# Trunk with convolution, gated recurrence, forgetting attention and feed-forward layers

A Trainium2 kernel in Tile, and a series of changes to it. Each change is traced through the code, then its result is given.

The activations stay resident in SBUF as `xT`, and each layer normalises them, runs a feed-forward block in `CHUNKS`, then `mix` (a convolution, the `hgrn` recurrence and attention) and then a second feed-forward block in `CHUNKS`. Most dense products are three `F32R` matmuls over high and low parts from `mm3`, and `halved` computes its gate and up projections from seven block products per pair of feature blocks. The two `hgrn` generators advance in turn; each takes a scan over chunks for the states and a seven-level loop for the scores inside a chunk. PSUM banks come from one pool with tags "mm", "sc", "pt" and "po" holding 3, 2, 2 and 1 slots. Tile inserts the semaphores from the tile accesses, and `add_manual_dep` keeps the activation tables in order.

## The inputs

The reference program's inputs, by name, type and shape:

~~~text
x: float32 [1, 512, 1024]
ffn1_norm: float32 [2, 1024]
ffn1_w_in: float32 [2, 1024, 5632]
ffn1_w_out: float32 [2, 2816, 1024]
mix_norm: float32 [2, 1024]
w_mix_in: float32 [2, 1024, 3336]
conv_w: float32 [2, 3, 256]
hgrn_lb_logits: float32 [2, 256]
hgrn_out_gain: float32 [2, 64]
fox_q_gain: float32 [2, 64]
fox_k_gain: float32 [2, 64]
fox_f_bias: float32 [2, 8]
w_mix_out: float32 [2, 1024, 1024]
ffn2_norm: float32 [2, 1024]
ffn2_w_in: float32 [2, 1024, 5632]
ffn2_w_out: float32 [2, 2816, 1024]
~~~

## The kernel

This version passes the check below. Parts that the changes do not touch are left out, as marked.

~~~python
from contextlib import ExitStack
import concourse.bass as bass
import concourse.tile as tile
from concourse import mybir
from concourse._compat import with_exitstack
from concourse.masks import make_identity
F32 = mybir.dt.float32
F32R = mybir.dt.float32r
BF16 = mybir.dt.bfloat16
U8 = mybir.dt.uint8
I32 = mybir.dt.int32
AF = mybir.ActivationFunctionType
ALU = mybir.AluOpType
AX = mybir.AxisListType
LNEXP = "natural_log_exp_and_others"
SILU = "silu_and_others"
NOSYNC = mybir.DependencyInfo(mybir.DependencyClass.NoSync, mybir.DependencyReason.DATA)
BANKS = {"mm": 3, "sc": 2, "pt": 2, "po": 1}
LOOK, LAG = 3, 1
P = 128
T = 512
D = 1024
DEPTH = 2
KD = D // P
FF = 2816
NFF = FF // P
CHUNKS = ((0, 8), (8, 8), (16, 6))
SKEW_HELD, SKEW_MOVING = 16, 48
EPS = 1e-6
CH = 64
NCH = T // CH
HD = 64
NH = 8
C_X, C_B, C_C, H_Q, H_F, H_I, H_G = (256 * i for i in range(7))
F_Q, F_K, F_V, F_F = 1792, 2304, 2816, 3328
class Trunk:
    def __init__(self, ctx, tc):
# ... lines 38 to 40 left out
        self.const = ctx.enter_context(tc.tile_pool(name="const", bufs=1))
        self.res = ctx.enter_context(tc.tile_pool(name="res", bufs=1))
        self.wp = ctx.enter_context(tc.tile_pool(name="wp", bufs=1))
        self.ps = ctx.enter_context(
            tc.tile_pool(name="ps", bufs=1, space=bass.MemoryType.PSUM)
        )
        self.ident = self.const.tile([P, P], F32, tag="ident", name="ident")
        make_identity(nc, self.ident)
        self.ones_mean = self.const.tile([P, P], F32, tag="ones_mean", name="ones_mean")
        nc.vector.memset(self.ones_mean, 1.0 / D)
        self.epsc = self.const.tile([P, 1], F32, tag="epsc", name="epsc")
        nc.vector.memset(self.epsc, EPS)
        self.xT = self.res.tile([P, KD, T], F32, tag="xT", name="xT")
# ... lines 54 to 58 left out
    def build_consts(self, scratch):
        nc = self.nc
        c = self.const
        self.ones_r = c.tile([1, P], F32, tag="ones_r", name="ones_r")
        nc.vector.memset(self.ones_r, 1.0)
        self.ones_blk = c.tile([P, P], F32, tag="ones_blk", name="ones_blk")
# ... lines 65 to 67 left out
        self.heads2 = c.tile([P, 2], F32, tag="heads2", name="heads2")
# ... lines 69 to 71 left out
        self.smask = c.tile([P, T], F32, tag="smask", name="smask")
        nc.vector.memset(self.smask, 1.0)
        nc.vector.memset(self.smask.rearrange("p (c t) -> p c t", t=CH)[:, :, 0:1], 0.0)
        self.identb = c.tile([P, P], BF16, tag="identb", name="identb")
        nc.vector.tensor_copy(self.identb, self.ident)
        self.utri = c.tile([P, T], F32R, tag="utri", name="utri")
        self.maskb = c.tile([P, P], BF16, tag="maskb", name="maskb")
        self.lmask = c.tile([P, 6, P], U8, tag="lmask", name="lmask")
# ... lines 80 to 105 left out
    def n(self, s):
        self.uid += 1
        return f"{s}_{self.uid}"
    def bank(self, tag):
        return self.ps.tile([P, T], F32, tag=tag, name=self.n(tag), bufs=BANKS[tag])
    def next4(self):
        self.ntog += 1
        return [self.bank(t) for t in (("mm", "mm", "mm", "po"), ("sc", "sc", "pt", "pt"))[self.ntog % 2]]
    def table(self, name):
        p = self.nc.scalar.preload_act_table_set(name)
        for user in self.tab_users:
            self.tc.add_manual_dep(p.ins, user, NOSYNC, reason="table order")
        self.tab_users = []
        self.tab = p.ins.name
    def act(self, out, in_, func, **kw):
        i = self.nc.scalar.activation(out, in_, func, **kw)
        if self.tab is not None:
            self.tc.add_manual_dep(i.ins, self.tab, NOSYNC, reason="table order")
        self.tab_users.append(i.ins.name)
    def follow(self, engine, i):
        if engine in self.chain:
            self.tc.add_manual_dep(i.ins, self.chain[engine], NOSYNC, reason="opening order")
        self.chain[engine] = i.ins.name
    def granule(self, parts, kk, ahead=True, skew=0):
        nc = self.nc
        c = sum(ap.shape[1] for ap in parts)
        st = self.wp.tile([P, 1024], F32, tag="st", name=self.n("st"), bufs=2)
# ... lines 133 to 142 left out
    def parted(self, src, pieces=1, skew=0):
        nc = self.nc
        n = src.shape[1]
        hl = self.wp.tile([P, 2 * 1024 + 64], F32R, tag="hl", name=self.n("hl"), bufs=3)
        hh, ll = (hl[:, a + skew : a + skew + n] for a in (0, 1024))
        w = n // pieces
        for c in range(0, n, w):
            hi, lo = hh[:, c : c + w], ll[:, c : c + w]
            a = nc.scalar.copy(hi, src[:, c : c + w])
            b = nc.vector.tensor_sub(lo, src[:, c : c + w], hi)
            if pieces > 1:
                self.follow("a", a)
                self.follow("v", b)
        return hh, ll
    def mm3(self, acc, ah, al, bh, bl, first, last):
        nc = self.nc
        nc.tensor.matmul(acc, ah, bh, start=first, stop=False, skip_group_check=True)
        nc.tensor.matmul(acc, ah, bl, start=False, stop=False, skip_group_check=True)
        nc.tensor.matmul(acc, al, bh, start=False, stop=last, skip_group_check=True)
    def stream(self, *args, **kw):
        for _ in self.stream_steps(*args, **kw):
            pass
    def stream_steps(self, jobs, parts_of, act, nk, mid=None, pre=None):
        k = 0
        while k < nk:
            kk = min(2, nk - k)
            if callable(mid) and k == nk - 2:
                mid()
            if pre is not None:
# ... lines 172 to 194 left out
    def xact(self, k):
        return self.xh[k], self.xl[k]
    def begin_norm(self, gain_ap):
        nc = self.nc
        self.gain = self.const.tile([P, KD], F32, tag="gain", name=self.n("gain"), bufs=2)
        nc.sync.dma_start(self.gain, gain_ap.rearrange("(k p) -> p k", p=P))
        self.sqacc = None
    def norm_part(self, j, pool, xj=None, part=None):
# ... lines 203 to 205 left out
        if part != 1:
            x2 = self.res.tile([P, 2, T], F32R, tag=f"x{j}", name=self.n("x2"))
# ... lines 208 to 217 left out
        if j == 0:
            self.sqacc = self.res.tile([P, T], F32, tag="sqa", name=self.n("sqa"))
            nc.scalar.activation(self.sqacc, xj, AF.Square)
        else:
            sq = pool.tile([P, T], F32, tag=self.tt, name=self.n("sq"), bufs=self.tb)
            nc.scalar.activation(sq, xj, AF.Square)
            nc.vector.tensor_add(self.sqacc, self.sqacc, sq)
    def rsqrt(self, out, v, r, t):
        nc = self.nc
        nc.scalar.activation(t, r, AF.Square)
        nc.vector.scalar_tensor_tensor(out=t, in0=v, scalar=EPS, in1=t, op0=ALU.add, op1=ALU.mult)
        nc.vector.tensor_scalar(t, t, scalar1=-0.5, scalar2=1.5, op0=ALU.mult, op1=ALU.add)
        nc.vector.tensor_mul(out, r, t)
    def end_norm(self, bank, pool):
        nc = self.nc
        nc.tensor.matmul(bank, self.ones_mean, self.sqacc, start=True, stop=True)
        r = pool.tile([P, T], F32, tag=self.tt, name=self.n("nr"), bufs=self.tb)
        t = pool.tile([P, T], F32, tag=self.tt, name=self.n("nt"), bufs=self.tb)
        self.table(LNEXP)
        self.act(r, bank, AF.Ln, bias=self.epsc)
        self.act(r, r, AF.Exp, scale=-0.5)
        self.inv = self.res.tile([P, T], F32, tag="inv", name=self.n("inv"))
        self.rsqrt(self.inv, bank, r, t)
    def ffn(self, w_in, w_out, next_gain, covered, begin=None, out=None):
        nc = self.nc
        tc = self.tc
        with tc.tile_pool(name=self.n("ffn"), bufs=1) as fp:
# ... lines 245 to 247 left out
            for f0, nf in CHUNKS:
                self.hh = [
                    fp.tile([P, 2, T], F32R, tag=f"hh{q}", name=self.n("hh")) for q in range(nf // 2)
                ]
                self.hl = [
                    fp.tile([P, 2, T], F32R, tag=f"hl{q}", name=self.n("hl")) for q in range(nf // 2)
# ... lines 254 to 267 left out
                    def parts(k, kk, dg=dg):
                        r = slice((f0 + k) * P, (f0 + k + kk) * P)
                        return [w_out[r, dg * 512 : (dg + 1) * 512]]
# ... lines 271 to 296 left out
    def cover(self, fp, w_in, covered, begin, then):
# ... lines 298 to 300 left out
        for f in range(0, covered, 2):
            banks = self.next4()
            def parts(k, kk, f=f):
                r = slice(k * P, (k + kk) * P)
                return [w_in[r, f * P : (f + 2) * P], w_in[r, FF + f * P : FF + (f + 2) * P]]
            opening = f == 0
            def norm():
                self.end_norm(self.bank("pt" if self.ntog % 2 == 0 else "po"), fp)
                self.xparts = self.halves_of_x(fp)
                for _ in range(2 if begin is not None else 7):
                    next(self.xparts)
# ... lines 312 to 317 left out
            if opening and begin is not None:
                nt = iter(["xh4", "xl4", "xh5", "xl5", "xh6", "xl6", "hh2", "hl2", "hh3", "hl3"])
                self.build_consts(lambda dt: fp.tile([P, T], dt, tag=next(nt), name=self.n("c")))
# ... lines 321 to 329 left out
            def finish(f=f, banks=banks):
                for i in range(2):
                    self.finish(fp, f, i, banks[2 * i], banks[2 * i + 1])
# ... lines 333 to 335 left out
    def finish(self, fp, f, i, pg, pu):
        nc = self.nc
        gi = fp.tile([P, T], F32, tag="g1", name=self.n("gi"), bufs=2)
        ui = fp.tile([P, T], F32, tag="u2", name=self.n("ui"), bufs=2)
        nc.vector.tensor_mul(gi, pg, self.inv)
        nc.vector.tensor_mul(ui, pu, self.inv)
        self.act(gi, gi, AF.Silu)
        nc.vector.tensor_mul(ui, gi, ui)
        hh, hl = self.hh[f // 2][:, i, :], self.hl[f // 2][:, i, :]
        nc.scalar.copy(hh, ui)
        nc.vector.tensor_sub(hl, ui, hh)
    def halves_of_x(self, fp):
        nc = self.nc
        H = T // 2
        xn = []
        for q in range(4):
            xq = fp.tile([P, 2, T], F32, tag=("hh2", "hl2", "hh3", "hl3")[q], name=self.n("xn"))
            for i in range(2):
                k = 2 * q + i
                nc.vector.scalar_tensor_tensor(
                    out=xq[:, i, :], in0=self.xT[:, k, :], scalar=self.gain[:, k : k + 1],
                    in1=self.inv, op0=ALU.mult, op1=ALU.mult,
                )
            xn.append(xq)
        quarter = lambda a, b: [xn[2 * a + i][:, :, b * H : (b + 1) * H] for i in range(2)]
        both = lambda t: [t[:, 2 * i : 2 * i + 2, :] for i in range(2)]
        def minus(out, a, b):
            for o, u, v in zip(out, a, b):
                nc.vector.tensor_sub(o, u, v)
            return out
        self.xc = {}
        def part(name, src):
            c = len(self.xc)
            hi, lo = (
                fp.tile([P, 4, H], F32R, tag=f"x{w}{c}", name=self.n("xc")) for w in "hl"
            )
            for h, l, u in zip(both(hi), both(lo), src):
                nc.scalar.copy(h, u)
                nc.vector.tensor_sub(l, u, h)
            self.xc[name] = hi, lo
        b11, b12, b21, b22 = (quarter(a, b) for a in range(2) for b in range(2))
        yield part("P1", b11)
        yield part("P2", b21)
        t1 = both(fp.tile([P, 4, H], F32, tag="S", name=self.n("T"), bufs=3))
        minus(t1, b12, b11)
        t2 = minus(b11, b22, t1)
        yield part("P6", t2)
        yield part("P5", t1)
        yield part("P7", minus(b12, b22, b12))
        yield part("P3", b22)
        yield part("P4", minus(b21, b21, t2))
    def halved(self, fp, w_in, fa, fb, f0):
        nc = self.nc
        H = T // 2
        ORDER = ("P1", "P2", "P6", "P5", "P7", "P3", "P4")
        steps = [(f, p) for f in range(fa, fb, 2) for p in ORDER]
        raw, sums, parts = {}, {}, {}
        def load(f):
            for q in range(4):
                t = self.res.tile(
                    [P, 4, 2 * P], F32, tag=f"x{4 * ((f - fa) // 2 % 2) + q}", name=self.n("w")
                )
                c = (q // 2) * FF + f * P
                nc.sync.dma_start(
                    t,
                    w_in[(q % 2) * 512 : (q % 2) * 512 + 512, c : c + 2 * P].rearrange(
                        "(k p) c -> p k c", p=P
                    ),
                )
                raw[f, q] = t
        def combine(f, name):
            a11, a12, a21, a22 = (raw[f, q] for q in range(4))
            s = lambda i: sums[f, i]
            t = s(2) if name == 4 else fp.tile([P, 4, 2 * P], F32, tag="S", name=self.n("S"), bufs=3)
            a, b, op = {
                1: lambda: (a21, a22, ALU.add),
                2: lambda: (s(1), a11, ALU.subtract),
                3: lambda: (a11, a21, ALU.subtract),
                4: lambda: (a12, s(2), ALU.subtract),
            }[name]()
            nc.vector.tensor_tensor(t, a, b, op=op)
            sums[f, name] = t
        def prepare(f, p):
            a11, a12, a21, a22 = (raw[f, q] for q in range(4))
            if p in ("P7", "P3"):
                combine(f, 3 if p == "P7" else 4)
            src = {
                "P1": a11, "P2": a12, "P6": sums.get((f, 2)), "P5": sums.get((f, 1)),
                "P7": sums.get((f, 3)), "P3": sums.get((f, 4)), "P4": a22,
            }[p]
            hi, lo = self.parted(src.rearrange("p k c -> p (k c)"), skew=SKEW_HELD)
            parts[f, p] = [a.rearrange("p (k c) -> p k c", k=4) for a in (hi, lo)]
        def product(f, p, bank, first, last):
            hi, lo = parts.pop((f, p))
            xh, xl = self.xc[p]
            for i in range(2):
                acc, c = bank[:, i * H : (i + 1) * H], slice(i * P, (i + 1) * P)
                for k in range(4):
                    self.mm3(
                        acc, hi[:, k, c], lo[:, k, c], xh[:, k, :], xl[:, k, :],
                        first and i == 0 and k == 0, last and i == 1 and k == 3,
                    )
        tmp = lambda tag: fp.tile([P, T], F32, tag=tag, name=self.n(tag), bufs=2)
        LEAD = 2
        load(fa)
        for f, p in steps[:LEAD]:
            prepare(f, p)
        yield
        for n, (f, p) in enumerate(steps):
            if p == "P1" and f == fa:
                combine(f, 1)
                combine(f, 2)
            if n + LEAD < len(steps):
                prepare(*steps[n + LEAD])
            if f + 2 < fb:
                if p == "P1":
                    load(f + 2)
                elif p in ("P7", "P3"):
                    combine(f + 2, 1 if p == "P7" else 2)
            if p == "P1":
                self.ntog += 1
                a, b, c = (
                    self.bank(t) for t in (("mm", "mm", "mm"), ("sc", "sc", "pt"))[self.ntog % 2]
                )
            product(
                f, p, {"P2": c, "P5": b, "P3": b}.get(p, a), p in ("P1", "P2", "P5"),
                p in ("P2", "P3", "P4"),
            )
            if p == "P1":
                g1 = tmp("g1")
                nc.scalar.copy(g1, a)
            elif p == "P2":
                nc.vector.tensor_add(g1, g1, c)
                self.act(g1, g1, AF.Silu)
            elif p == "P6":
                g2 = tmp("g2")
                nc.scalar.copy(g2, a)
            elif p == "P5":
                u2 = tmp("u2")
                nc.scalar.copy(u2, b)
            elif p == "P7":
                nc.vector.tensor_add(u2, u2, a)
            elif p == "P3":
                nc.vector.tensor_add(g2, g2, b)
                self.act(g2, g2, AF.Silu)
            else:
                q = (f - f0) // 2
                pair = lambda t: t.rearrange("p (i t) -> p i t", i=2)
                y = fp.tile([P, 2, T], F32, tag="S", name=self.n("y"), bufs=3)
                nc.vector.tensor_mul(y[:, :, H:], pair(g2), pair(u2))
                nc.vector.tensor_mul(y[:, :, :H], pair(g1), pair(a))
                nc.scalar.copy(self.hh[q], y)
                nc.vector.tensor_sub(self.hl[q], y, self.hh[q])
            yield
    def lower_bounds(self, logits):
        nc = self.nc
        with self.tc.tile_pool(name="lbt", bufs=1) as tp:
            lg = tp.tile([P, DEPTH, 2], F32, tag="lg", name="lg")
            nc.sync.dma_start(lg, logits.rearrange("l (r p) -> p l r", p=P))
            m = tp.tile([P, 2], F32, tag="m", name="m")
# ... lines 496 to 498 left out
            e = tp.tile([P, DEPTH, 2], F32, tag="e", name="e")
# ... lines 500 to 502 left out
            s = tp.tile([P, 2], F32, tag="s", name="s")
# ... lines 504 to 509 left out
            self.lb = self.const.tile([P, DEPTH, 2], F32, tag="lb", name="lb")
            self.lb1 = self.const.tile([P, DEPTH, 2], F32, tag="lb1", name="lb1")
            cum = tp.tile([P, 2], F32, tag="cum", name="cum")
            nc.vector.tensor_copy(cum, e[:, 0, :])
            for l in range(DEPTH):
                if l:
                    nc.vector.tensor_add(cum, cum, e[:, l, :])
                d = tp.tile([P, 2], F32, tag="d", name="d", bufs=2)
# ... lines 518 to 525 left out
            one = tp.tile([P, DEPTH, 2], F32, tag="one", name="one")
# ... lines 527 to 534 left out
    def mix(self, l, w, w_out, conv_w, out_gain, q_gain, k_gain, f_bias, next_gain):
        nc, tc = self.nc, self.tc
        FM2 = [slice(0, P), slice(P, 2 * P)]
        TOK = [slice(c, c + P) for c in (0, 128, 256, 384)]
        with tc.tile_pool(name=self.n("mix"), bufs=1) as mp:
            col = lambda name, n: mp.tile([P, n], F32, tag=name, name=self.n(name))
            pair = lambda p, tag, dt=F32: [
                p.tile([P, T], dt, tag=f"{tag}{i}", name=self.n(tag)) for i in range(2)
            ]
            self.yh = pair(mp, "cyh", F32R) + [None, None]
            self.yl = [None] * 4
            self.mp = mp
            og, qkg, fb, cw = col("og", 1), col("qkg", 1), col("fb", NH), col("cw", 6)
            as_col = lambda v: v.rearrange("(p o) -> p o", o=1)
            for h in range(2):
                nc.gpsimd.dma_start(og[64 * h : 64 * h + 64, :], as_col(out_gain))
            nc.gpsimd.dma_start(qkg[:64, :], as_col(q_gain))
            nc.gpsimd.dma_start(qkg[64:, :], as_col(k_gain))
            nc.vector.tensor_scalar(qkg[:64, :], qkg[:64, :], scalar1=HD**-0.5, scalar2=None, op0=ALU.mult)
            nc.gpsimd.dma_start(fb, f_bias.partition_broadcast(P))
            for i in range(3):
                nc.gpsimd.dma_start(
                    cw[:, 2 * i : 2 * i + 2], conv_w[i].rearrange("(c p) -> p c", p=P)
                )
            def cols(*spans):
                return lambda k, kk: [w[k * P : (k + kk) * P, a : a + n] for a, n in spans]
            def features_steps(spans, banks, mid=None):
                bs = [self.bank(t) for t in banks]
                yield from self.stream_steps(
                    [(b, c, None) for b, c in zip(bs, FM2)], cols(*spans), self.xact, KD, mid
                )
                return bs
            def features(*args):
                g = features_steps(*args)
                while True:
                    try:
                        next(g)
                    except StopIteration as e:
                        return e.value
            def tokens(a, banks=("mm", "mm")):
                bs = [self.bank(t) for t in banks]
                jobs = []
                for i in range(4):
                    acc = bs[i // 2][:, 256 * (i % 2) : 256 * (i % 2) + 256]
                    jobs.append((acc, slice(0, 256), TOK[i]) + ((False,) if i % 2 else ()))
                yield from self.stream_steps(jobs, cols((a, 256)), self.xact, KD)
                return bs
            with tc.tile_pool(name=self.n("hg"), bufs=1) as hp:
# ... lines 583 to 594 left out
                self.table(LNEXP)
                ib = self.bank("pt")
                for i in range(4):
                    nc.tensor.matmul(
                        ib[:, i : i + 1], inv[0:1, TOK[i]], self.ones_r[0:1, 0:1],
                        start=True, stop=True,
                    )
                self.invc, self.inv2 = col("invc", 4), col("inv2", 4)
                nc.vector.tensor_copy(self.invc, ib[:, 0:4])
                nc.vector.scalar_tensor_tensor(
                    out=self.inv2, in0=self.invc, scalar=1.0 / HD, in1=self.invc,
                    op0=ALU.mult, op1=ALU.mult,
                )
                bq = features([(H_Q, 256)], ("mm", "mm"))
                q2 = [mp.tile([P, 2, T], F32, tag=f"hy{i}", name=self.n("q2")) for i in range(2)]
                for i in range(2):
                    nc.vector.tensor_mul(q[i], bq[i], inv)
                    for hh in range(2):
                        r = slice(64 * hh, 64 * hh + 64)
                        nc.gpsimd.memset(q2[i][r, 1 - hh, :], 0.0)
                        nc.sync.dma_start(q2[i][r, hh, :], q[i][r, :])
                bv = [self.bank(t) for t in ("mm", "sc", "sc", "mm")]
                self.stream(
                    [(bv[i][:, :264], slice(0, 264), TOK[i]) for i in range(4)],
                    cols((H_I, 256), (F_F, 8)), self.xact, KD,
                )
                v = hp.tile([P, 4, 256], F32, tag="v", name=self.n("v"))
                zf = mp.tile([P, 4, NH], F32, tag="zf", name=self.n("zf"))
                for i in range(4):
                    nc.scalar.activation(
                        v[:, i, :], bv[i][:, :256], AF.Copy, scale=self.invc[:, i : i + 1]
                    )
                    nc.vector.scalar_tensor_tensor(
                        out=zf[:, i, :], in0=bv[i][:, 256:264], scalar=self.invc[:, i : i + 1],
                        in1=fb, op0=ALU.mult, op1=ALU.add,
                    )
                run = [self.hgrn(l, pr, hp, z[pr], q[pr], q2[pr], v, sg[pr], og) for pr in range(2)]
                half = [{}, {}]
                def projections():
                    for hf in range(2):
                        yield from self.fox_qkv(mp, hf, tokens, half)
                dense = projections()
                step = 0
                while run:
                    for g in list(run):
                        if next(g, "end") == "end":
                            run.remove(g)
                        step += 1
                        if step > 2:
# ... lines 644 to 647 left out
            with tc.tile_pool(name=self.n("at"), bufs=1) as ap_:
# ... lines 649 to 651 left out
                inv2 = ap_.tile([P, T], F32, tag="t", name=self.n("iv2"), bufs=self.tb)
                nc.scalar.activation(inv2, inv, AF.Square)
                def conv():
                    for i in range(2):
                        bx, bc = yield from features_steps(
                            [(C_X + i * P, P), (C_C + i * P, P)], ("mm", "mm")
                        )
                        self.conv_in(ap_, i, bx, bc, inv2, cw)
                    bb = yield from features_steps([(C_B, 256)], ("mm", "mm"))
                    for i in range(2):
                        self.conv_out(ap_, i, bb[i])
                def beside(attend, dense):
                    for n, _ in enumerate(attend):
                        if n >= 2:
                            next(dense, None)
                    for _ in dense:
                        pass
                self.begin_norm(next_gain)
                order = [2, 3, 4, 5, 0, 1, 6, 7]
                def rows(k0, a, n):
                    return lambda k, kk: [
                        w_out[order[k0 + k] * P : (order[k0 + k] + kk) * P, a : a + n]
                    ]
                def act(k0):
                    return lambda k: (self.yh[order[k0 + k]], self.yl[order[k0 + k]])
                def add(j, bank):
                    nc.vector.tensor_add(self.xT[:, j, :], bank, self.xT[:, j, :])
                def most():
                    for dg in range(4):
                        banks = [self.bank("mm") for _ in range(2)]
                        yield from self.stream_steps(
                            [(bk, c, None) for bk, c in zip(banks, FM2)],
                            rows(0, 256 * dg, 256), act(0), 6,
                        )
                        for i in range(2):
                            add(2 * dg + i, banks[i])
# ... lines 688 to 700 left out
    def conv_in(self, pool, i, px, pc, inv2, cw):
        nc = self.nc
        u = pool.tile([P, T], F32, tag="t", name=self.n("cu"), bufs=self.tb)
        y = self.mp.tile([P, T], F32, tag=f"cyl{i}", name=self.n("cy"))
# ... lines 705 to 712 left out
        nc.vector.scalar_tensor_tensor(
            out=y[:, 2:], in0=u[:, : T - 2], scalar=tap(0), in1=y[:, 2:], op0=ALU.mult, op1=ALU.add
        )
        self.cy = getattr(self, "cy", {})
        self.cy[i] = y
    def conv_out(self, pool, i, pb):
        nc = self.nc
        y = self.cy[i]
        u = pool.tile([P, T], F32, tag="t", name=self.n("cu"), bufs=self.tb)
        nc.vector.tensor_mul(u, pb, self.inv)
        nc.vector.tensor_mul(u, y, u)
        self.yl[i] = self.mp.tile([P, T], F32R, tag=f"cyl{i}", name=self.n("cyl"))
        nc.scalar.copy(self.yh[i], u)
        nc.vector.tensor_sub(self.yl[i], u, self.yh[i])
    def hgrn(self, l, pr, hp, z, q, q2, v, sg, og):
        nc = self.nc
        tmp = lambda: hp.tile([P, T], F32, tag="t", name=self.n("t"), bufs=self.tb)
        own = lambda tag, shape: hp.tile(shape, F32, tag=f"{tag}{pr}", name=self.n(tag))
        lb, lb1 = self.lb[:, l, pr : pr + 1], self.lb1[:, l, pr : pr + 1]
        h, t, n = tmp(), tmp(), tmp()
        nc.vector.tensor_scalar(h, z, scalar1=0.0, scalar2=0.5, op0=ALU.min, op1=ALU.mult)
        nc.vector.tensor_sub(t, h, z)
        self.act(h, h, AF.Exp)
        self.act(n, t, AF.Exp)
        lk, b = own("lk", [P, 2, T]), own("b", [P, T])
        lf, k = lk[:, 0, :], lk[:, 1, :]
        nc.vector.scalar_tensor_tensor(out=lf, in0=n, scalar=lb, in1=h, op0=ALU.mult, op1=ALU.add)
        nc.vector.tensor_add(n, n, h)
        self.act(lf, lf, AF.Ln)
        self.act(n, n, AF.Ln)
        nc.vector.tensor_sub(lf, lf, n)
        nc.vector.tensor_tensor_scan(b, self.smask, lf, 0.0, op0=ALU.mult, op1=ALU.add)
        nc.vector.tensor_sub(t, t, n)
        self.act(k, t, AF.Exp, bias=lb1)
        kb = own("kb", [P, T])
        nc.vector.scalar_tensor_tensor(
            out=kb, in0=t, scalar=lb1, in1=b, op0=ALU.add, op1=ALU.subtract
        )
        yield
# ... lines 752 to 760 left out
        for i in range(4):
            nc.tensor.transpose(tb[:, i * P : (i + 1) * P], kd[:, i * P : (i + 1) * P], self.ident)
        kt = tmp()
        nc.scalar.copy(kt, tb)
        dc = own("dc", [P, NCH])
        self.act(dc, b3[:, :, CH - 1], AF.Exp)
        nc.vector.memset(dc[:, 0:1], 0.0)
        qe = hp.tile([P, T], F32, tag=f"z{pr}", name=self.n("qe"))
        self.act(qe, b, AF.Exp)
        nc.vector.tensor_mul(qe, qe, q)
        yield
        U, dec, S = tmp(), tmp(), own("S", [P, HD, NCH])
        U3, dec3 = (a.rearrange("p (v c) -> p v c", c=NCH) for a in (U, dec))
        ub = [self.bank("pt") for _ in range(2)]
        for i in range(4):
            for par, hh in ((0, 0), (1, 1), (0, 1), (1, 0)):
                r = slice(CH * par, CH * par + CH)
                o = slice(64 * hh, 64 * hh + 64)
                nc.tensor.matmul(
                    ub[par][o, i * HD : (i + 1) * HD],
                    kt[r, i * P + 64 * hh : i * P + 64 * hh + 64],
                    v[r, i, pr * P + 64 * hh : pr * P + 64 * hh + 64], start=True, stop=True,
                )
        for par in range(2):
            nc.scalar.copy(
                U3[:, :, par::2], ub[par][:, :256].rearrange("p (i v) -> p v i", i=4)
            )
        nc.scalar.copy(dec3, dc.unsqueeze(1).to_broadcast([P, HD, NCH]))
        nc.vector.tensor_tensor_scan(
            S.rearrange("p v c -> p (v c)"), dec, U, 0.0, op0=ALU.mult, op1=ALU.add
        )
        yield
        A = own("A", [P, 2, 4, P])
        A8 = A.rearrange("p h i t -> p (h i) t")
        for lev in range(7):
            w = 2**lev // 2
            half = lambda a, i: a.rearrange("p (n two w) -> p n two w", two=2, w=w)[:, :, i, :]
            e = tmp()
            if lev < 2:
                if lev == 0:
                    nc.vector.tensor_mul(e, q, k)
                else:
                    self.act(half(e, 1), half(lf, 1), AF.Exp)
                    nc.vector.tensor_mul(half(e, 1), half(e, 1), half(q, 1))
                    nc.vector.tensor_mul(half(e, 0), half(e, 1), half(k, 0))
                sb = self.bank("sc")
                for i in range(4):
                    nc.tensor.matmul(
                        sb[:, i:8:4], e[:, i * P : (i + 1) * P], self.heads2, start=True, stop=True
                    )
                d = sb[:, :8].unsqueeze(2)
                if lev == 0:
                    nc.vector.tensor_mul(
                        A8, self.ident.unsqueeze(1).to_broadcast([P, 8, P]), d.to_broadcast([P, 8, P])
                    )
                else:
                    m = self.lmask[:, 0, 1::2].unsqueeze(1).to_broadcast([P, 8, P // 2])
                    nc.vector.copy_predicated(A8[:, :, 1::2], m, d.to_broadcast([P, 8, P // 2]))
                    S2 = own("lk", [P, NCH - 1, P])
                    for hh in range(2):
                        o = slice(64 * hh, 64 * hh + 64)
                        nc.gpsimd.memset(S2[o, :, 64 - 64 * hh : P - 64 * hh], 0.0)
                        nc.scalar.copy(
                            S2[o, :, o], S[o, :, : NCH - 1].rearrange("p v c -> p c v")
                        )
                yield
                continue
            n2 = T // (2 * w)
            ref = b.rearrange("p (n s) -> p n s", s=2 * w)[:, :, w - 1 : w].to_broadcast(
                [P, n2, w]
            )
            nc.vector.tensor_add(half(e, 0), half(kb, 0), ref)
            nc.vector.tensor_sub(half(e, 1), half(b, 1), ref)
            self.act(e, e, AF.Exp)
            e2 = tmp().rearrange("p (h t) -> p h t", h=2)
            nc.vector.tensor_mul(
                e2.rearrange("p h (n w) -> p h n w", w=w),
                half(e, 1).unsqueeze(1).to_broadcast([P, 2, n2, w]),
                q2.rearrange("p h (n two w) -> p h n two w", two=2, w=w)[:, :, :, 1, :],
            )
            sb = self.bank("sc")
            s2 = sb.rearrange("p (h t) -> p h t", h=2)
            for i in range(4):
                t = slice(64 * i, 64 * i + 64)
                nc.tensor.matmul(
                    s2[:, :, t], e[:, i * P : (i + 1) * P], e2[:, :, t], start=True, stop=True
                )
            nc.vector.copy_predicated(
                half(A.rearrange("p h i t -> p (h i t)"), 1).rearrange("p (g n) w -> p g n w", g=8),
                half(self.lmask[:, lev - 1, :], 1).unsqueeze(1).to_broadcast([P, 8, 64 // w, w]),
                sb.rearrange("p (g n w) -> p g n w", g=8, w=w),
            )
            yield
        ob = self.bank("po")
        for i in range(4):
            for hh in range(2):
                o = slice(64 * hh, 64 * hh + 64)
                nc.tensor.matmul(
                    ob[o, i * P : (i + 1) * P],
                    v[:, i, pr * P + 64 * hh : pr * P + 64 * hh + 64],
                    A[:, hh, i, :], start=i == 0, stop=False, skip_group_check=True,
                )
        for c in range(1, NCH):
            t = slice(c * CH, (c + 1) * CH)
            nc.tensor.matmul(
                ob[:, t], S2[:, c - 1, :], qe[:, t],
                start=False, stop=c == NCH - 1, skip_group_check=True,
            )
        o, sq, r, t = tmp(), tmp(), tmp(), tmp()
        nc.scalar.activation(sq, ob, AF.Square)
        nc.scalar.copy(o, ob)
        yield
        mb = self.bank("sc")
        nc.tensor.matmul(mb, self.ones_blk, sq, start=True, stop=True)
        self.act(r, mb, AF.Ln, bias=self.epsc)
        self.act(r, r, AF.Exp, scale=-0.5)
        self.rsqrt(r, mb, r, t)
        nc.vector.tensor_mul(o, o, r)
        nc.vector.scalar_tensor_tensor(out=o, in0=o, scalar=og, in1=sg, op0=ALU.mult, op1=ALU.mult)
        y = self.mp.tile([P, 2, T], F32R, tag=f"hy{pr}", name=self.n("hy"))
        self.yh[2 + pr], self.yl[2 + pr] = y[:, 0, :], y[:, 1, :]
        nc.scalar.copy(self.yh[2 + pr], o)
        nc.vector.tensor_sub(self.yl[2 + pr], o, self.yh[2 + pr])
    def fox_decay(self, mp, zf):
        nc = self.nc
        a = mp.tile([P, 4, NH], F32, tag="fa", name=self.n("fa"))
        lf = mp.tile([P, 4, NH], F32, tag="fl", name=self.n("fl"))
        nc.vector.scalar_tensor_tensor(out=a, in0=zf, scalar=-1.0, in1=zf, op0=ALU.mult, op1=ALU.min)
        self.act(a, a, AF.Exp)
        self.act(a, a, AF.Ln, bias=1.0)
        nc.vector.scalar_tensor_tensor(out=lf, in0=zf, scalar=0.0, in1=a, op0=ALU.min, op1=ALU.subtract)
        lh = mp.tile([P, 4, NH], F32R, tag="flh", name=self.n("flh"))
        ll = mp.tile([P, 4, NH], F32R, tag="fll", name=self.n("fll"))
        nc.scalar.copy(lh, lf)
        nc.vector.tensor_sub(ll, lf, lh)
        cb = self.bank("pt")
        for j in range(4):
            for part in (lh, ll):
                nc.tensor.matmul(
                    cb[:NH, j * P :], part[:, j, :], self.utri[:, : T - j * P],
                    start=j == 0 and part is lh, stop=j == 3 and part is ll,
                )
        self.negc = mp.tile([NH, 2, T], F32R, tag="negc", name=self.n("negc"))
        nc.scalar.activation(self.negc[:, 0, :], cb[:NH, :], AF.Copy, scale=-1.0)
        nc.vector.scalar_tensor_tensor(
            out=self.negc[:, 1, :], in0=cb[:NH, :], scalar=-1.0, in1=self.negc[:, 0, :],
            op0=ALU.mult, op1=ALU.subtract,
        )
    def fox_qkv(self, mp, hf, tokens, half):
        nc = self.nc
        qk = mp.tile([P, 4, 4, 2, HD], F32, tag="qk", name=self.n("qk"), bufs=2)
        for w, a in enumerate((F_Q, F_K)):
            for bi, bank in enumerate((yield from tokens(a + 256 * hf, ("mm", "po" if w and not hf else "mm")))):
                src = bank.rearrange("p (i h d) -> p i h d", i=2, h=4)
                s8 = lambda tag: mp.tile([P, 2, 4], F32, tag=tag, name=self.n(tag), bufs=2)
# ... lines 916 to 926 left out
        V = mp.tile([P, 4, 4, 2, HD], F32R, tag="V", name=self.n("V"), bufs=2)
# ... lines 928 to 937 left out
    def fox_prep(self, pool, h, qk, g):
        nc = self.nc
        tl = lambda p, tag: pool.tile([p, T], F32R, tag=tag, name=self.n(tag), bufs=2)
        QA, QB, KA, KB = tl(P, "QA"), tl(66, "QB"), tl(P, "KA"), tl(66, "KB")
# ... lines 942 to 961 left out
    def fox_attend(self, pool, hf, qkv, g):
        nc = self.nc
        qk, V = qkv
        tl = lambda tag, n: pool.tile([P, T], F32, tag=tag, name=self.n(tag), bufs=n)
        def scores(ops, i):
            QA, QB, KA, KB = ops
# ... lines 968 to 972 left out
            s1 = lambda tag: pool.tile([P, 1], F32, tag=tag, name=self.n(tag), bufs=3)
# ... lines 974 to 1014 left out
        for n, (h, i) in enumerate(items):
# ... lines 1016 to 1021 left out
            if i % 2 == 0:
                PH, PL = (
                    pool.tile([P, 4, 2, P], F32R, tag=t_, name=self.n(t_), bufs=2)
# ... lines 1025 to 1039 left out
    def turn_x(self):
        nc = self.nc
        res, self.xo = [], []
        for h in range(2):
            for i in range(4):
# ... lines 1045 to 1050 left out
                o = self.res.tile([P, 2, T], F32, tag=f"x{4 * h + i}", name=self.n("xt"))
# ... lines 1052 to 1054 left out
        return res
    def open_x(self, x, gain, fp, k, loaded=False):
        if not loaded:
            if k == 0:
# ... lines 1059 to 1068 left out
    def open_rest(self, j, fp):
        self.nc.vector.tensor_copy(self.xT[:, j, :], self.xb[j])
        self.norm_part(j, fp, self.xb.pop(j), 1)
    def load_x(self, x, j, fp):
        nc = self.nc
        xs = fp.tile([P, T], F32, tag=f"x{'hl'[j % 2]}{j // 2}", name=self.n("xs"))
        xs = xs.rearrange("p (i d) -> p i d", i=4)
        nc.sync.dma_start(xs, x[0, :, j * P : (j + 1) * P].rearrange("(i p) d -> p i d", p=P))
        b = self.bank(("sc", "mm")[self.ntog % 2] if j % 4 < 3 else ("pt", "po")[self.ntog % 2])
        for i in range(4):
            nc.tensor.transpose(b[:, i * P : (i + 1) * P], xs[:, i, :], self.ident)
        return b
# ... lines 1081 to 1101 left out
_INS = [
# ... lines 1103 to 1106 left out
def kernel(**inputs):
# ... lines 1108 to 1112 left out
    for name in _INS:
        a = np.ascontiguousarray(inputs[name])
        arrays[f"in_{name}_dram"] = a
        args.append(
            nc.dram_tensor(
# ... lines 1118 to 1120 left out
    out = nc.dram_tensor("out_0_dram", (1, T, D), F32, kind="ExternalOutput").ap()
# ... lines 1122 to 1126 left out
~~~

## The check

Each version is built for the chip and then run in the instruction-level simulator with its race detector on. The run must end, and the outputs must be finite and agree with the reference within bounds. A version can fail by a data race (a PSUM bank conflict among them), a semaphore race, a deadlock, NaN or inf, wrong values, a read of memory that it has not written, or a refusal by the build. The simulator fills memory that was never written with NaN and refuses most reads of bytes that still belong to an earlier tile. Tile gives a tile its slot at its first write; tiles of one tag take their slots in the order in which the code first writes them, while other ready work may be reordered; a deadlock over slots is found when the kernel is built.

## Change 1, to the kernel above

This one passes the check and is taken as given; a later change starts from it.

~~~diff
--- before.py
+++ after.py
@@ -795,6 +795,7 @@
         for lev in range(7):
             w = 2**lev // 2
             half = lambda a, i: a.rearrange("p (n two w) -> p n two w", two=2, w=w)[:, :, i, :]
+            later = lambda a: half(a, 1).rearrange("p (i n) w -> p i n w", i=4)
             e = tmp()
             if lev < 2:
                 if lev == 0:
~~~

## Change 2, on top of change 1

~~~diff
--- before.py
+++ after.py
@@ -541,8 +541,8 @@
             pair = lambda p, tag, dt=F32: [
                 p.tile([P, T], dt, tag=f"{tag}{i}", name=self.n(tag)) for i in range(2)
             ]
-            self.yh = pair(mp, "cyh", F32R) + [None, None]
-            self.yl = [None] * 4
+            self.yh = pair(mp, "cyh", F32R) + pair(mp, "hyh", F32R)
+            self.yl = [None, None] + pair(mp, "hyl", F32R)
             self.mp = mp
             og, qkg, fb, cw = col("og", 1), col("qkg", 1), col("fb", NH), col("cw", 6)
             as_col = lambda v: v.rearrange("(p o) -> p o", o=1)
@@ -606,13 +606,8 @@
                     op0=ALU.mult, op1=ALU.mult,
                 )
                 bq = features([(H_Q, 256)], ("mm", "mm"))
-                q2 = [mp.tile([P, 2, T], F32, tag=f"hy{i}", name=self.n("q2")) for i in range(2)]
                 for i in range(2):
                     nc.vector.tensor_mul(q[i], bq[i], inv)
-                    for hh in range(2):
-                        r = slice(64 * hh, 64 * hh + 64)
-                        nc.gpsimd.memset(q2[i][r, 1 - hh, :], 0.0)
-                        nc.sync.dma_start(q2[i][r, hh, :], q[i][r, :])
                 bv = [self.bank(t) for t in ("mm", "sc", "sc", "mm")]
                 self.stream(
                     [(bv[i][:, :264], slice(0, 264), TOK[i]) for i in range(4)],
@@ -628,7 +623,7 @@
                         out=zf[:, i, :], in0=bv[i][:, 256:264], scalar=self.invc[:, i : i + 1],
                         in1=fb, op0=ALU.mult, op1=ALU.add,
                     )
-                run = [self.hgrn(l, pr, hp, z[pr], q[pr], q2[pr], v, sg[pr], og) for pr in range(2)]
+                run = [self.hgrn(l, pr, hp, z[pr], q[pr], v, sg[pr], og) for pr in range(2)]
                 half = [{}, {}]
                 def projections():
                     for hf in range(2):
@@ -724,7 +719,7 @@
         self.yl[i] = self.mp.tile([P, T], F32R, tag=f"cyl{i}", name=self.n("cyl"))
         nc.scalar.copy(self.yh[i], u)
         nc.vector.tensor_sub(self.yl[i], u, self.yh[i])
-    def hgrn(self, l, pr, hp, z, q, q2, v, sg, og):
+    def hgrn(self, l, pr, hp, z, q, v, sg, og):
         nc = self.nc
         tmp = lambda: hp.tile([P, T], F32, tag="t", name=self.n("t"), bufs=self.tb)
         own = lambda tag, shape: hp.tile(shape, F32, tag=f"{tag}{pr}", name=self.n(tag))
@@ -817,56 +812,43 @@
                 else:
                     m = self.lmask[:, 0, 1::2].unsqueeze(1).to_broadcast([P, 8, P // 2])
                     nc.vector.copy_predicated(A8[:, :, 1::2], m, d.to_broadcast([P, 8, P // 2]))
-                    S2 = own("lk", [P, NCH - 1, P])
-                    for hh in range(2):
-                        o = slice(64 * hh, 64 * hh + 64)
-                        nc.gpsimd.memset(S2[o, :, 64 - 64 * hh : P - 64 * hh], 0.0)
-                        nc.scalar.copy(
-                            S2[o, :, o], S[o, :, : NCH - 1].rearrange("p v c -> p c v")
-                        )
                 yield
                 continue
-            n2 = T // (2 * w)
             ref = b.rearrange("p (n s) -> p n s", s=2 * w)[:, :, w - 1 : w].to_broadcast(
-                [P, n2, w]
+                [P, T // (2 * w), w]
             )
             nc.vector.tensor_add(half(e, 0), half(kb, 0), ref)
             nc.vector.tensor_sub(half(e, 1), half(b, 1), ref)
             self.act(e, e, AF.Exp)
-            e2 = tmp().rearrange("p (h t) -> p h t", h=2)
-            nc.vector.tensor_mul(
-                e2.rearrange("p h (n w) -> p h n w", w=w),
-                half(e, 1).unsqueeze(1).to_broadcast([P, 2, n2, w]),
-                q2.rearrange("p h (n two w) -> p h n two w", two=2, w=w)[:, :, :, 1, :],
-            )
-            sb = self.bank("sc")
-            s2 = sb.rearrange("p (h t) -> p h t", h=2)
-            for i in range(4):
-                t = slice(64 * i, 64 * i + 64)
-                nc.tensor.matmul(
-                    s2[:, :, t], e[:, i * P : (i + 1) * P], e2[:, :, t], start=True, stop=True
-                )
-            nc.vector.copy_predicated(
-                half(A.rearrange("p h i t -> p (h i t)"), 1).rearrange("p (g n) w -> p g n w", g=8),
-                half(self.lmask[:, lev - 1, :], 1).unsqueeze(1).to_broadcast([P, 8, 64 // w, w]),
-                sb.rearrange("p (g n w) -> p g n w", g=8, w=w),
-            )
+            nc.vector.tensor_mul(half(e, 1), half(e, 1), half(q, 1))
+            for hh in range(2):
+                sb = self.bank("sc")
+                r = slice(64 * hh, 64 * hh + 64)
+                for i in range(4):
+                    c = slice(i * P, (i + 1) * P)
+                    nc.tensor.matmul(sb[:, c], e[r, c], e[r, c], start=True, stop=True)
+                nc.vector.copy_predicated(
+                    later(A[:, hh].rearrange("p i t -> p (i t)")),
+                    half(self.lmask[:, lev - 1, :], 1).unsqueeze(1).to_broadcast([P, 4, 64 // w, w]),
+                    later(sb),
+                )
             yield
         ob = self.bank("po")
-        for i in range(4):
-            for hh in range(2):
-                o = slice(64 * hh, 64 * hh + 64)
+        for hh in range(2):
+            o = slice(64 * hh, 64 * hh + 64)
+            for i in range(4):
                 nc.tensor.matmul(
                     ob[o, i * P : (i + 1) * P],
                     v[:, i, pr * P + 64 * hh : pr * P + 64 * hh + 64],
                     A[:, hh, i, :], start=i == 0, stop=False, skip_group_check=True,
                 )
-        for c in range(1, NCH):
-            t = slice(c * CH, (c + 1) * CH)
-            nc.tensor.matmul(
-                ob[:, t], S2[:, c - 1, :], qe[:, t],
-                start=False, stop=c == NCH - 1, skip_group_check=True,
-            )
+        for hh in range(2):
+            o = slice(64 * hh, 64 * hh + 64)
+            for c in range(1, NCH):
+                nc.tensor.matmul(
+                    ob[o, c * CH : (c + 1) * CH], S[o, :, c - 1], qe[o, c * CH : (c + 1) * CH],
+                    start=False, stop=c == NCH - 1, skip_group_check=True,
+                )
         o, sq, r, t = tmp(), tmp(), tmp(), tmp()
         nc.scalar.activation(sq, ob, AF.Square)
         nc.scalar.copy(o, ob)
@@ -878,8 +860,6 @@
         self.rsqrt(r, mb, r, t)
         nc.vector.tensor_mul(o, o, r)
         nc.vector.scalar_tensor_tensor(out=o, in0=o, scalar=og, in1=sg, op0=ALU.mult, op1=ALU.mult)
-        y = self.mp.tile([P, 2, T], F32R, tag=f"hy{pr}", name=self.n("hy"))
-        self.yh[2 + pr], self.yl[2 + pr] = y[:, 0, :], y[:, 1, :]
         nc.scalar.copy(self.yh[2 + pr], o)
         nc.vector.tensor_sub(self.yl[2 + pr], o, self.yh[2 + pr])
     def fox_decay(self, mp, zf):
~~~

The change drops `q2`, `e2` and `S2`, computes scores and state outputs per head from 64-partition slices, and gives the `hgrn` outputs their own tiles. Two things are to be checked: whether each product of `S[o, :, c - 1]` adds to the partial sum that the `A` products left in `ob`, and whether `later(sb)` picks the score columns that belong to `lmask` and `A`.

For `hh` 0 the `A` products write `ob[o, ...]` on partitions 0-63, with `start=i == 0`. As the Trainium skill's page "PSUM — Partial Sum Buffer" states, that flag clears the bits of the bank on the written quadrants only. Blocks 1 to 3 therefore overwrite and set their bits, and `hh` 1 does the same on quadrants 2 and 3. All 512 columns are set before any `S[o, :, c - 1]` product, which has `start=False` and so adds. The two row tiles of those products write different quadrants. Each contracts the 64 features of one head.

`later` maps (i, n, j) to column 128i + 2wn + w + j, for both `sb` and `A[:, hh]`. `half(self.lmask[:, lev - 1, :], 1)` gives column 2wn + w + j, repeated over four `i`. Score, mask and target agree, and each `sb` is filled across 512 columns from one row tile before it is read.

Storage does not grow: the four "hyh" and "hyl" tiles take 4 × 2 KiB, as the two 4 KiB "hy" tiles did.

Verdict: it passes the check.

Result: the version passed the check.

## Change 3, on top of change 2

~~~diff
--- before.py
+++ after.py
@@ -729,8 +729,7 @@
         nc.vector.tensor_sub(t, h, z)
         self.act(h, h, AF.Exp)
         self.act(n, t, AF.Exp)
-        lk, b = own("lk", [P, 2, T]), own("b", [P, T])
-        lf, k = lk[:, 0, :], lk[:, 1, :]
+        lf, k, b = own("lf", [P, T]), own("k", [P, T]), own("b", [P, T])
         nc.vector.scalar_tensor_tensor(out=lf, in0=n, scalar=lb, in1=h, op0=ALU.mult, op1=ALU.add)
         nc.vector.tensor_add(n, n, h)
         self.act(lf, lf, AF.Ln)
@@ -766,19 +765,19 @@
         yield
         U, dec, S = tmp(), tmp(), own("S", [P, HD, NCH])
         U3, dec3 = (a.rearrange("p (v c) -> p v c", c=NCH) for a in (U, dec))
-        ub = [self.bank("pt") for _ in range(2)]
-        for i in range(4):
-            for par, hh in ((0, 0), (1, 1), (0, 1), (1, 0)):
-                r = slice(CH * par, CH * par + CH)
+        for par in range(2):
+            ub = self.bank("pt")
+            r = slice(CH * par, CH * par + CH)
+            for hh in range(2):
                 o = slice(64 * hh, 64 * hh + 64)
-                nc.tensor.matmul(
-                    ub[par][o, i * HD : (i + 1) * HD],
-                    kt[r, i * P + 64 * hh : i * P + 64 * hh + 64],
-                    v[r, i, pr * P + 64 * hh : pr * P + 64 * hh + 64], start=True, stop=True,
-                )
-        for par in range(2):
+                for i in range(4):
+                    nc.tensor.matmul(
+                        ub[o, i * HD : (i + 1) * HD],
+                        kt[r, i * P + 64 * hh : i * P + 64 * hh + 64],
+                        v[r, i, pr * P + 64 * hh : pr * P + 64 * hh + 64], start=True, stop=True,
+                    )
             nc.scalar.copy(
-                U3[:, :, par::2], ub[par][:, :256].rearrange("p (i v) -> p v i", i=4)
+                U3[:, :, par::2], ub[:, :256].rearrange("p (i v) -> p v i", i=4)
             )
         nc.scalar.copy(dec3, dc.unsqueeze(1).to_broadcast([P, HD, NCH]))
         nc.vector.tensor_tensor_scan(
@@ -790,7 +789,6 @@
         for lev in range(7):
             w = 2**lev // 2
             half = lambda a, i: a.rearrange("p (n two w) -> p n two w", two=2, w=w)[:, :, i, :]
-            later = lambda a: half(a, 1).rearrange("p (i n) w -> p i n w", i=4)
             e = tmp()
             if lev < 2:
                 if lev == 0:
@@ -821,16 +819,22 @@
             nc.vector.tensor_sub(half(e, 1), half(b, 1), ref)
             self.act(e, e, AF.Exp)
             nc.vector.tensor_mul(half(e, 1), half(e, 1), half(q, 1))
+            sb = [self.bank("sc") for _ in range(2)]
+            for i in range(4):
+                c = slice(i * P, (i + 1) * P)
+                for hh in range(2):
+                    r = slice(64 * hh, 64 * hh + 64)
+                    nc.tensor.matmul(
+                        sb[hh][:, 64 * i : 64 * i + 64], e[r, c], half(e[r, c], 1),
+                        start=True, stop=True,
+                    )
             for hh in range(2):
-                sb = self.bank("sc")
-                r = slice(64 * hh, 64 * hh + 64)
-                for i in range(4):
-                    c = slice(i * P, (i + 1) * P)
-                    nc.tensor.matmul(sb[:, c], e[r, c], e[r, c], start=True, stop=True)
                 nc.vector.copy_predicated(
-                    later(A[:, hh].rearrange("p i t -> p (i t)")),
+                    half(A[:, hh].rearrange("p i t -> p (i t)"), 1).rearrange(
+                        "p (i n) w -> p i n w", i=4
+                    ),
                     half(self.lmask[:, lev - 1, :], 1).unsqueeze(1).to_broadcast([P, 4, 64 // w, w]),
-                    later(sb),
+                    sb[hh][:, :256].rearrange("p (i n w) -> p i n w", i=4, w=w),
                 )
             yield
         ob = self.bank("po")
~~~

The change multiplies only the later-half columns of `e` into two compact "sc" banks held together, separates `lf` from `k`, and fills `ub` by parity. Two things are to be checked: whether the columns that `half(e[r, c], 1)` streams land in `sb[hh]` in the order that `copy_predicated` reads them, and whether both "sc" banks can be held at once without blocking another holder of that tag.

`half(e[r, c], 1)` has shape (64, 64/w, w): 64 moving columns, `n` outer and `w` inner. They land contiguously in `sb[hh][:, 64 * i : 64 * i + 64]`, at column 64i + wn + j. The read `sb[hh][:, :256].rearrange("p (i n w) -> p i n w", i=4, w=w)` uses that same index, and four `i` fill all 256 columns. The target in `A[:, hh]` is 128i + 2wn + w + j, and the mask is 2wn + w + j: the same later-half tokens.

"sc" has 2 slots, and the list takes two tiles that live together, so they are two banks. `hh` 0 and 1 are different row tiles; the Trainium skill's page "PSUM — Partial Sum Buffer" forbids these on one bank quadrant at the same time, and here each bank gets one. Both banks are filled and read by their `copy_predicated` before the `yield`, so the other generator never meets a half-used pair. In the printed lines, earlier "sc" tiles have their readers earlier in the code, so both slots come free.

`lf` plus `k` occupy the former 4 KiB, and each `ub` is copied out within its own pass of `par`.

Verdict: it passes the check.

Result: the version passed the check.

## Change 4, to the kernel above

~~~diff
--- before.py
+++ after.py
@@ -154,9 +154,14 @@
                 self.follow("a", a)
                 self.follow("v", b)
         return hh, ll
-    def mm3(self, acc, ah, al, bh, bl, first, last):
-        nc = self.nc
-        nc.tensor.matmul(acc, ah, bh, start=first, stop=False, skip_group_check=True)
+    def mm3(self, acc, ah, al, bh, bl, first, last, parted=False):
+        nc = self.nc
+        n = bh.shape[-1]
+        for c in (slice(0, n // 2), slice(n // 2, n)) if parted else (slice(0, n),):
+            nc.tensor.matmul(
+                acc[:, c], ah, bh[:, c], start=first and c.start == 0, stop=False,
+                skip_group_check=True,
+            )
         nc.tensor.matmul(acc, ah, bl, start=False, stop=False, skip_group_check=True)
         nc.tensor.matmul(acc, al, bh, start=False, stop=last, skip_group_check=True)
     def stream(self, *args, **kw):
@@ -348,6 +353,8 @@
         nc = self.nc
         H = T // 2
         xn = []
+        self.ngain = self.const.tile([P, KD], F32, tag="ngain", name=self.n("ngain"))
+        nc.scalar.activation(self.ngain, self.gain, AF.Copy, scale=-1.0)
         for q in range(4):
             xq = fp.tile([P, 2, T], F32, tag=("hh2", "hl2", "hh3", "hl3")[q], name=self.n("xn"))
             for i in range(2):
@@ -390,42 +397,34 @@
         ORDER = ("P1", "P2", "P6", "P5", "P7", "P3", "P4")
         steps = [(f, p) for f in range(fa, fb, 2) for p in ORDER]
         raw, sums, parts = {}, {}, {}
+        def quarter(f, q):
+            c = (q // 2) * FF + f * P
+            return w_in[(q % 2) * 512 : (q % 2) * 512 + 512, c : c + 2 * P].rearrange(
+                "(k p) c -> p k c", p=P
+            )
         def load(f):
-            for q in range(4):
+            for q in (2, 3, 0, 1):
                 t = self.res.tile(
                     [P, 4, 2 * P], F32, tag=f"x{4 * ((f - fa) // 2 % 2) + q}", name=self.n("w")
                 )
-                c = (q // 2) * FF + f * P
-                nc.sync.dma_start(
-                    t,
-                    w_in[(q % 2) * 512 : (q % 2) * 512 + 512, c : c + 2 * P].rearrange(
-                        "(k p) c -> p k c", p=P
-                    ),
-                )
+                nc.sync.dma_start(t, quarter(f, q))
                 raw[f, q] = t
-        def combine(f, name):
-            a11, a12, a21, a22 = (raw[f, q] for q in range(4))
-            s = lambda i: sums[f, i]
-            t = s(2) if name == 4 else fp.tile([P, 4, 2 * P], F32, tag="S", name=self.n("S"), bufs=3)
-            a, b, op = {
-                1: lambda: (a21, a22, ALU.add),
-                2: lambda: (s(1), a11, ALU.subtract),
-                3: lambda: (a11, a21, ALU.subtract),
-                4: lambda: (a12, s(2), ALU.subtract),
-            }[name]()
-            nc.vector.tensor_tensor(t, a, b, op=op)
-            sums[f, name] = t
+            nc.gpsimd.dma_start(raw[f, 2], quarter(f, 3), accum_op=ALU.add)
+        def second(f):
+            t = sums[f] = fp.tile([P, 4, 2 * P], F32, tag="S", name=self.n("S"), bufs=3)
+            nc.vector.tensor_add(t, raw[f, 2], raw[f, 0])
+        def third(f):
+            nc.gpsimd.dma_start(raw[f, 0], quarter(f, 2), accum_op=ALU.add)
+        def fourth(f):
+            nc.gpsimd.dma_start(raw[f, 1], sums[f], accum_op=ALU.add)
         def prepare(f, p):
-            a11, a12, a21, a22 = (raw[f, q] for q in range(4))
-            if p in ("P7", "P3"):
-                combine(f, 3 if p == "P7" else 4)
             src = {
-                "P1": a11, "P2": a12, "P6": sums.get((f, 2)), "P5": sums.get((f, 1)),
-                "P7": sums.get((f, 3)), "P3": sums.get((f, 4)), "P4": a22,
+                "P1": raw[f, 0], "P2": raw[f, 1], "P6": sums.get(f), "P5": raw[f, 2],
+                "P7": raw[f, 0], "P3": raw[f, 1], "P4": raw[f, 3],
             }[p]
             hi, lo = self.parted(src.rearrange("p k c -> p (k c)"), skew=SKEW_HELD)
             parts[f, p] = [a.rearrange("p (k c) -> p k c", k=4) for a in (hi, lo)]
-        def product(f, p, bank, first, last):
+        def product(f, p, bank, first, last, parted):
             hi, lo = parts.pop((f, p))
             xh, xl = self.xc[p]
             for i in range(2):
@@ -434,6 +433,7 @@
                     self.mm3(
                         acc, hi[:, k, c], lo[:, k, c], xh[:, k, :], xl[:, k, :],
                         first and i == 0 and k == 0, last and i == 1 and k == 3,
+                        parted and i == 0 and k == 0,
                     )
         tmp = lambda tag: fp.tile([P, T], F32, tag=tag, name=self.n(tag), bufs=2)
         LEAD = 2
@@ -443,15 +443,17 @@
         yield
         for n, (f, p) in enumerate(steps):
             if p == "P1" and f == fa:
-                combine(f, 1)
-                combine(f, 2)
+                second(f)
+            if p == "P1":
+                third(f)
+                fourth(f)
             if n + LEAD < len(steps):
                 prepare(*steps[n + LEAD])
             if f + 2 < fb:
                 if p == "P1":
                     load(f + 2)
-                elif p in ("P7", "P3"):
-                    combine(f + 2, 1 if p == "P7" else 2)
+                elif p == "P7":
+                    second(f + 2)
             if p == "P1":
                 self.ntog += 1
                 a, b, c = (
@@ -459,20 +461,20 @@
                 )
             product(
                 f, p, {"P2": c, "P5": b, "P3": b}.get(p, a), p in ("P1", "P2", "P5"),
-                p in ("P2", "P3", "P4"),
+                p in ("P2", "P3", "P4"), n == 0,
             )
             if p == "P1":
                 g1 = tmp("g1")
-                nc.scalar.copy(g1, a)
+                nc.scalar.activation(g1, a, AF.Copy, scale=-1.0)
             elif p == "P2":
                 nc.vector.tensor_add(g1, g1, c)
                 self.act(g1, g1, AF.Silu)
             elif p == "P6":
                 g2 = tmp("g2")
-                nc.scalar.copy(g2, a)
+                nc.scalar.activation(g2, a, AF.Copy, scale=-1.0)
             elif p == "P5":
                 u2 = tmp("u2")
-                nc.scalar.copy(u2, b)
+                nc.scalar.activation(u2, b, AF.Copy, scale=-1.0)
             elif p == "P7":
                 nc.vector.tensor_add(u2, u2, a)
             elif p == "P3":
~~~

The change forms the weight sums in `halved` with accumulating DMAs and additions, negates three bank copies, adds `ngain`, and splits each call's first matmul. Two things are to be checked: whether the signs of the blocks that `halves_of_x` builds agree with those sums and negated copies, and whether `third` and `fourth` add into `raw[f, 0]` and `raw[f, 1]` only after every read of the original quarters.

`halves_of_x` scales every `xq` with `scalar=self.gain[:, k : k + 1]`, for all eight `k`; `ngain` is filled but not used there. `part("P1", b11)` and `part("P2", b21)` therefore hold positive blocks. In `halved`, "P1" multiplies `raw[f, 0]`, a11, and "P2" multiplies `raw[f, 1]`, a12. Bank `a` then holds a11·b11. `nc.scalar.activation(g1, a, AF.Copy, scale=-1.0)` makes it −a11·b11, and `nc.vector.tensor_add(g1, g1, c)` gives a12·b21 − a11·b11. The gate is the sum over both halves of the contraction, a11·b11 + a12·b21. The sign is wrong. "P6" has the same mismatch: `second` forms a21 + a22 + a11, while `t2 = minus(b11, b22, t1)` still belongs to a21 + a22 − a11.

The original quarters are read by `prepare` for "P1" and "P2" and by `second`, all ahead of `third(f)` and `fourth(f)` in the code. Tile orders the accumulating DMAs behind those reads, so that place holds.

`self.act(g1, g1, AF.Silu)` takes the wrong sum, and `y`, `self.hh` and the output carry it onward.

Verdict: it gives wrong values.

Result: the version gave wrong values.

~~~text
output 0 (1, 512, 1024): relative error 8.401e+00 (under 2e-2 is asked for); farthest at (0, 276, 1009): 971.2919921875 for 16.148723602294922
~~~
